# A change to a kernel

A Trainium2 kernel in raw Bass. Each change is traced through the code before it is run; then its result is given, and at the end why.

## The inputs

From the reference program:

~~~python
D_MODEL = 1024
BATCH = 1
SEQ = 256
DEPTH = 2
DEC_BATCH = 8
DEC_SEQ = 1
PAST_LEN = 2048
PAGE_SIZE = 128
D_A = D_MODEL // 2
H_A = 4
DK_A = D_A // H_A
DV_A = D_A // H_A
D_B = D_MODEL // 2
NB_B = 4
BS_B = D_B // NB_B
CONV_W = 4
RG_C = 8.0
H_C = 4
D_C = D_MODEL // 2
DK_C_TOT = D_MODEL // 4
DK_C = DK_C_TOT // H_C
DV_C = D_C // H_C
GATE_RANK = 16
GLA_TAU = 16.0
CHUNK = 64
FFN_DIM = 2816
N_SUB = 3
EPS = 1e-6
IN_SPLITS = (D_A, D_A, D_A, D_A, D_B, D_B, DK_C_TOT, DK_C_TOT, D_C, D_C, GATE_RANK, D_MODEL, D_MODEL, D_MODEL)
N_IN = sum(IN_SPLITS)
kernel_name = 'hybrid_hgrn2_rglru_gla_macaron_adaln_step'
_drawn_inputs = setup_inputs
def setup_inputs(seed: int = 0) -> dict:
    key = jax.random.key(seed)
    ks = iter(jax.random.split(key, 40))
    nrm = lambda shape, s: s * jax.random.normal(next(ks), shape, jnp.float32)
    a0 = jax.random.uniform(next(ks), (DEPTH, D_B), jnp.float32, minval=0.9, maxval=0.999)
    return {
        'x_prompt': nrm((BATCH, SEQ, D_MODEL), 1.0),
        'x_sample': nrm((DEC_BATCH, DEC_SEQ, D_MODEL), 1.0),
        'c_prompt': nrm((BATCH, D_MODEL), 1.0),
        'c_sample': nrm((DEC_BATCH, D_MODEL), 1.0),
        'state_hgrn': nrm((DEPTH, DEC_BATCH, H_A, DK_A, DV_A), 1.0),
        'state_conv': nrm((DEPTH, DEC_BATCH, CONV_W - 1, D_B), 1.0),
        'state_rglru': nrm((DEPTH, DEC_BATCH, D_B), 0.5),
        'state_gla': nrm((DEPTH, DEC_BATCH, H_C, DK_C, DV_C), 1.0),
        'w_ada': nrm((DEPTH, D_MODEL, N_SUB * 3 * D_MODEL), D_MODEL ** -0.5),
        'b_ada': nrm((DEPTH, N_SUB * 3 * D_MODEL), 0.02),
        'norm_gain': 1.0 + nrm((DEPTH, N_SUB, D_MODEL), 0.02),
        'w_ffn_in': nrm((DEPTH, 2, D_MODEL, 2 * FFN_DIM), D_MODEL ** -0.5),
        'w_ffn_out': nrm((DEPTH, 2, FFN_DIM, D_MODEL), FFN_DIM ** -0.5),
        'w_in': nrm((DEPTH, D_MODEL, N_IN), D_MODEL ** -0.5),
        'hgrn_lb_logits': nrm((DEPTH, D_A), 0.1),
        'hgrn_norm': 1.0 + nrm((DEPTH, DV_A), 0.02),
        'conv_w': nrm((DEPTH, CONV_W, D_B), CONV_W ** -0.5),
        'conv_b': nrm((DEPTH, D_B), 0.02),
        'rg_wa': nrm((DEPTH, NB_B, BS_B, BS_B), BS_B ** -0.5),
        'rg_ba': nrm((DEPTH, D_B), 0.02),
        'rg_wx': nrm((DEPTH, NB_B, BS_B, BS_B), BS_B ** -0.5),
        'rg_bx': nrm((DEPTH, D_B), 0.02),
        'rg_lambda': jnp.log(a0) - jnp.log1p(-a0),
        'gla_w_alpha': nrm((DEPTH, GATE_RANK, DK_C_TOT), GATE_RANK ** -0.5),
        'gla_b_alpha': nrm((DEPTH, DK_C_TOT), 0.02),
        'gla_norm': 1.0 + nrm((DEPTH, DV_C), 0.02),
        'w_br_a': nrm((DEPTH, D_A, D_MODEL), D_A ** -0.5),
        'w_br_b': nrm((DEPTH, D_B, D_MODEL), D_B ** -0.5),
        'w_br_c': nrm((DEPTH, D_C, D_MODEL), D_C ** -0.5),
        'w_out': nrm((DEPTH, D_MODEL, D_MODEL), D_MODEL ** -0.5),
        'final_norm': 1.0 + nrm((D_MODEL,), 0.02),
    }
def setup_inputs(seed=0):
    import zlib
    import numpy as np
    out = dict(_drawn_inputs(seed))
    spreads = {}
    factors = {'hgrn_norm': 4.955,
     'conv_b': 2.745,
     'rg_ba': 8.0,
     'rg_bx': 7.784,
     'gla_b_alpha': 4.283,
     'gla_norm': 5.151,
     'final_norm': 2.765}
    for name, (base, spread) in spreads.items():
        noise = np.random.default_rng([zlib.crc32(name.encode()), seed]).standard_normal(out[name].shape)
        drawn = base * np.exp(spread * noise) if base else spread * noise
        out[name] = __import__('jax').numpy.asarray(drawn.astype(out[name].dtype))
    for name, factor in factors.items():
        out[name] = (out[name] * factor).astype(out[name].dtype)
    return out
~~~

## The kernel

This version passes the check below. Parts that the changes do not touch are left out, as marked.

~~~python
import concourse.bass as bass
from concourse import mybir
from contextlib import ExitStack
F = mybir.dt.float32
FR = mybir.dt.float32r
I32 = mybir.dt.int32
ACT = mybir.ActivationFunctionType
ALU = mybir.AluOpType
P = 128
D = 1024
KT = D // P
T, NB = 256, 8
NT = T + NB
NL = 2
FFN = 2816
FT = FFN // P
H = 4
EPS = 1e-6
SLOTS, RAW, LOOK, UC = 4, 6, 3, 1024
WARM = 10
U_IN, U_OUT, U_MIX = 2 * FT, 3 * KT, 84
OUT_K = (8, 8, 6)
BASE = {}
_at = 0
for _name, _n in (("in0", U_IN), ("out0", U_OUT), ("mix", U_MIX), ("in1", U_IN), ("out1", U_OUT)):
    BASE[_name] = _at
    _at += _n
UNITS = _at
ADA_BLOCKS = [(0, 0), (0, 1)]
ADA_FIRST = {}
def plan_ada():
    for l in range(NL):
        for stage, places, blocks in (
                ("in0", (7, 17, 27, 37), [(l, 2), (l, 3)]),
                ("out0", (7, 15), [(l, 4)]),
                ("mix", (10, 22, 34, 46, 60, 70), [(l, 5), (l, 6), (l, 7)]),
                ("in1", (7, 17, 27, 37), [(l, 8), (l + 1, 0)]),
                ("out1", (7, 15), [(l + 1, 1)])):
            blocks = [b for b in blocks if b[0] < NL]
            for n, place in enumerate(places[:2 * len(blocks)]):
                ADA_FIRST[(l, stage, place)] = 8 * len(ADA_BLOCKS) + 4 * n
            ADA_BLOCKS.extend(blocks)
plan_ada()
def ada_done(l, stage, place):
    n = ADA_FIRST.get((l, stage, place))
    return None if n is None or n % 8 == 0 else n // 8
def load_order():
    out = [("a", n) for n in range(4)] + [("m", n) for n in range(LOOK)] + [("a", n) for n in range(4, 16)]
    for l in range(NL):
        for stage, count in (("in0", U_IN), ("out0", U_OUT), ("mix", U_MIX), ("in1", U_IN), ("out1", U_OUT)):
            for k in range(count):
                n = l * UNITS + BASE[stage] + k
                if n >= LOOK:
                    out.append(("m", n))
                if (l, stage, k) in ADA_FIRST:
                    out += [("a", ADA_FIRST[(l, stage, k)] + i) for i in range(4)]
    return out
LOADS = load_order()
LOAD_AT = {load: c for c, load in enumerate(LOADS)}
HEAD = dict(sq=0, ms=1, weigh=1, root=1, inverse=1, spread=2, scaled=2, high=3, low=3)
HEAD_AT = dict(A=59, C=67)
C_AQ, C_AF, C_AI, C_AG, C_BX, C_BG = 0, 512, 1024, 1536, 2048, 2560
C_CQ, C_CK, C_CV, C_CG, C_CA, C_MA, C_MB, C_MC = 3072, 3328, 3584, 4096, 4608, 4624, 5648, 6672
def mixer_units():
    out = []
    for kind, n in (("f", 4), ("q", 4), ("i", 4)):
        out += [("in", kind, j) for j in range(n)]
    out += [("ca", "ca", 0), ("ca", "ca", 1)]
    for kind, n in (("cq", 2), ("ck", 2), ("cv", 4), ("bx", 4), ("bg", 4)):
        out += [("in", kind, j) for j in range(n)]
    out += [("rg", "wa", 0), ("rg", "wx", 0)]
    for kind, n in (("cg", 4), ("ag", 4), ("ma", 8)):
        out += [("in", kind, j) for j in range(n)]
    for j in range(4):
        out += [("in", "mb", 2 * j), ("in", "mb", 2 * j + 1), ("br", "b", j)]
    out += [("in", "mc", j) for j in range(4)]
    out += [("br", "a", j) for j in range(4)]
    out += [("in", "mc", j) for j in range(4, 8)]
    out += [("br", "c", j) for j in range(4)]
    out += [("out", "o", j) for j in range(8)]
    return out
MIX = mixer_units()
assert len(MIX) == U_MIX
COLS = dict(f=C_AF, q=C_AQ, i=C_AI, cq=C_CQ, ck=C_CK, cv=C_CV, bx=C_BX, bg=C_BG, cg=C_CG, ag=C_AG,
            ma=C_MA, mb=C_MB, mc=C_MC)
BY_ACT = {"f", "bx", "bg", "wa", "wx", "ma", "mb", "mc"}
def mixer_groups():
    out = []
    for u, (kind, what, j) in enumerate(MIX):
        e = "A" if what in BY_ACT else "V"
        if kind in ("in", "out"):
            out.append((e, what, j, u))
        elif kind == "ca" and j == 1:
            out.append((e, what, 0, u))
        elif kind == "rg":
            out += [(e, what, n, u) for n in range(4)]
        elif kind == "br":
            out += [(e, "br" + what, 2 * j + n, u) for n in range(2)]
    return out
MG = mixer_groups()
GI = {(what, j): n for n, (_, what, j, _) in enumerate(MG)}
EV_IN, EV_OUT, EV_MIX = "AV" * FT, "V" * KT, "".join(g[0] for g in MG)
EV = EV_IN + EV_OUT + EV_MIX + EV_IN + EV_OUT
G_BASE = {"in0": 0, "out0": 2 * FT, "mix": 2 * FT + KT, "in1": 2 * FT + KT + len(MG),
          "out1": 4 * FT + KT + len(MG)}
EV_TOT = {e: EV.count(e) for e in "AV"}
def ev_count(e, g):
    return EV[:g].count(e)
SCRATCH = 4096
PC = dict(gain=0, convw=24, convb=40, rba=44, rbx=48, lam=52, glab=56, hnorm=58, gnorm=59, lb=60,
          fnorm=68, bada=76, L1=148, l1m=152, oml=156, nsp=160)
NPAR = 164
LEVELS = [0, 1, 2, 4, 8, 16, 32, 64, 128]
PE_LV = {"A": [16 + 4 * i for i in range(9)], "C": [25 + 3 * i for i in range(9)]}
BATCHES = [("A", 0), ("A", 1), ("A", 2), ("A", 3), ("C", 0), ("C", 1)]
def trunk(nc, x_prompt, x_sample, c_prompt, c_sample, state_hgrn, state_conv, state_rglru, state_gla,
          w_ada, b_ada, norm_gain, w_ffn_in, w_ffn_out, w_in, hgrn_lb_logits, hgrn_norm, conv_w,
          conv_b, rg_wa, rg_ba, rg_wx, rg_bx, rg_lambda, gla_w_alpha, gla_b_alpha, gla_norm, w_br_a,
          w_br_b, w_br_c, w_out, final_norm, y_p, y_s, hg_p, hg_s, cv_p, cv_s, rl_p, rl_s, gl_p, gl_s):
    ctx = ExitStack()
    with ctx:
        def sem(name):
            return ctx.enter_context(nc.semaphore(name))
        def sb(name, shape, dt=F, c=ctx):
            return c.enter_context(nc.sbuf_tensor(name, shape, dt))
        raw = sb("raw", [P, RAW, UC])
        whi = sb("whi", [P, SLOTS, UC], FR)
        wlo = sb("wlo", [P, SLOTS, UC], FR)
        x = sb("x", [P, KT, NT])
        hH = sb("hH", [P, KT, NT], FR)
        hL = sb("hL", [P, KT, NT], FR)
        tmp = sb("tmp", [P, KT, NT])
        mod = sb("mod", [P, 72, 9])
        Gs = sb("Gs", [P, KT, 9])
        gate = sb("gate", [P, KT, 9])
        par_all = sb("par_all", [P, NL, NPAR])
        cst = sb("cst", [P, KT, 32])
        ident = sb("ident", [P, P])
        ones = sb("ones", [P, T])
        mask = sb("mask", [P, 8, P])
        rstd = sb("rstd", [P, 1, NT])
        t8 = sb("t8", [P, KT, NB])
        epst = sb("epst", [P, 1])
        scrap = sb("scrap", [P, 1])
        adaT = sb("adaT", [P, 2 * P])
        onecol = sb("onecol", [P, 2 * H - 1])
        sc = {"A": sb("scA", [P, H, 384]), "C": sb("scC", [P, H, 384])}
        VTA = sb("VTA", [P, 2, 512])
        st = sb("st", [P, 2, NB, P])
        vblk1 = sb("vblk1", [40, NB * P])
        sTs = sb("sTs", [40, 2, 512])
        wal = sb("wal", [16, 256])
        tail = sb("tail", [P, 4, 20])
        cbuf = sb("cbuf", [P, 4, 32])
        fS = sb("fS", [P, 6, NB])
        with ExitStack() as c0:
            stage = sb("stage", [P, 2, D], c=c0)
            xc = sb("xc", [16, 2, D], c=c0)
            rows = sb("rows", [P, 4, P], c=c0)
            setup_t = sb("setup_t", [P, 8, 16], c=c0)
        with ExitStack() as c1:
            hidH = sb("hidH", [P, FT, NT], FR, c=c1)
            hidL = sb("hidL", [P, FT, NT], FR, c=c1)
            sil = sb("sil", [P, 2, NT], c=c1)
            hid = sb("hid", [P, 2, NT], c=c1)
        c2 = ctx.enter_context(ExitStack())
        yH = sb("yH", [P, 12, NT], FR, c=c2)
        yL = sb("yL", [P, 12, NT], FR, c=c2)
        B = {"A": sb("bA", [P, 4, NT], c=c2), "C": sb("bC", [P, 2, NT], c=c2)}
        Q = {"A": sb("qA", [P, 4, NT], c=c2), "C": sb("qC", [P, 2, NT], c=c2)}
        K = {"A": sb("kA", [P, 4, NT], c=c2), "C": sb("kC", [P, 2, NT], c=c2)}
        V = {"A": sb("vA", [P, 4, NT], c=c2), "C": sb("vC", [P, 4, NT], c=c2)}
        GT = {"A": sb("gA", [P, 4, NT], c=c2), "C": sb("gC", [P, 4, NT], c=c2)}
        ca = sb("ca", [16, NT], c=c2)
        XB = sb("XB", [P, 8, NT], c=c2)
        X = {"A": sb("xA", [P, 2, 4, NT], c=c2), "C": sb("xC", [P, 2, 2, NT], c=c2)}
        sg = sb("sg", [P, 2, NT], c=c2)
        flat = lambda t_: t_[:, :, :].rearrange("p k t -> p (k t)")
        O = {"A": Q["A"], "C": V["C"]}
        VT = {"A": VTA, "C": flat(V["A"])[:, 0:D].rearrange("p (t n) -> p t n", t=2)}
        KTT = flat(K["A"])[:, 0:D].rearrange("p (t n) -> p t n", t=2)
# ... lines 182 to 185 left out
        BK = [ctx.enter_context(nc.psum_tensor(f"bank{i}", [P, 512], F)) for i in range(8)]
        AUX = BK[4:]
# ... lines 188 to 192 left out
        PER = {}
        S = {}
        def event(name, per=1):
            S[name], PER[name] = sem(name), per
# ... lines 197 to 233 left out
        def wait(eng, name, L, i=0):
            eng.wait_ge(S[name], L * PER[name] + i + 1)
        def bc(ap, shape):
            return ap.broadcast_to(shape)
        def unit(L, stage, k):
            return L * UNITS + BASE[stage] + k
        def raw_of(kind, n):
            return LOAD_AT[(kind, n)] % RAW
        def has_landed(eng, kind, n):
            c = LOAD_AT[(kind, n)]
            eng.wait_ge(landed[c % RAW], (c // RAW + 1) * 16)
        def load(sp, kind, n, dst, src):
            c = LOAD_AT[(kind, n)]
            if c >= RAW:
                was, m = LOADS[c - RAW]
                if was == "m":
                    sp.wait_ge(lo_done, m + 1 + SLOTS)
                else:
                    sp.wait_ge(S["ada_used"], m + 1)
            sp.dma_start(dst, src).then_inc(landed[c % RAW], 16)
        def cols_of(n):
            n %= UNITS
            for stage in ("out0", "out1"):
                if BASE[stage] <= n < BASE[stage] + U_OUT:
                    return OUT_K[(n - BASE[stage]) % 3] * P
            if BASE["mix"] <= n < BASE["mix"] + U_MIX:
                return 512 if MIX[n - BASE["mix"]][0] in ("ca", "rg") else UC
            return UC
        def split_hi(act, n):
            if n >= NL * UNITS:
                return
            s, r, w = n % SLOTS, raw_of("m", n), cols_of(n)
            has_landed(act, "m", n)
            act.wait_ge(unit_done, n + 1)
            nc.scalar.activation(whi[:, s, 0:w], raw[:, r, 0:w], ACT.Copy).then_inc(hi_done, 1)
        def split_lo(dve, n):
            if n >= NL * UNITS:
                return
            s, r, w = n % SLOTS, raw_of("m", n), cols_of(n)
            dve.wait_ge(hi_done, n + 1)
            nc.vector.tensor_tensor(wlo[:, s, 0:w], raw[:, r, 0:w], whi[:, s, 0:w].bitcast(F),
                                    ALU.subtract).then_inc(lo_done, 1)
        def unit_ready(pe, n):
            pe.wait_ge(lo_done, n + 1 + SLOTS)
        def unit_used(eng, n):
            eng.wait_ge(unit_done, n + 1 + SLOTS)
        def before_stage(eng, L, stage):
            b = G_BASE[stage]
            for e in "AV":
                if L * EV_TOT[e] + ev_count(e, b):
                    eng.wait_ge(evac[e], L * EV_TOT[e] + ev_count(e, b))
        def group_done(eng, L, stage, g):
            g += G_BASE[stage]
            e = EV[g]
            eng.wait_ge(evac[e], L * EV_TOT[e] + ev_count(e, g + 1))
        def mm3(out, s, col, rh, rl, start, stop):
            a, b = whi[:, s, col:col + P], wlo[:, s, col:col + P]
            nc.tensor.matmul(out, a, rh, start=start, stop=False)
            nc.tensor.matmul(out, a, rl, start=False, stop=False)
            return nc.tensor.matmul(out, b, rh, start=False, stop=stop)
        def st_in_count(i):
            return 16 * (i // 2 + 1 + (1 if i >= 4 else 0))
        def evacuated(eng, L, what, j):
            group_done(eng, L, "mix", GI[(what, j)])
        def in_mix(b):
            return ADA_BLOCKS[b][1] in (5, 6, 7)
        def ada_bank(b):
            return BK[3] if in_mix(b) else AUX[b % 2]
        ADA_BEFORE = [max((p_ for p_ in range(b) if in_mix(p_) == in_mix(b) and (in_mix(b) or p_ % 2 == b % 2)),
                          default=None) for b in range(len(ADA_BLOCKS))]
        row_src = []
        for l in range(NL):
            row_src.append([
                (PC["gain"], norm_gain[l].rearrange("s (k p) -> (s k) p", p=P)),
                (PC["convw"], conv_w[l].rearrange("j (k p) -> (j k) p", p=P)),
                (PC["convb"], conv_b[l].rearrange("(k p) -> k p", p=P)),
                (PC["rba"], rg_ba[l].rearrange("(k p) -> k p", p=P)),
                (PC["rbx"], rg_bx[l].rearrange("(k p) -> k p", p=P)),
                (PC["lam"], rg_lambda[l].rearrange("(k p) -> k p", p=P)),
                (PC["glab"], gla_b_alpha[l].rearrange("(k p) -> k p", p=P)),
                (PC["hnorm"], hgrn_norm[l:l + 1, :]),
                (PC["gnorm"], gla_norm[l:l + 1, :]),
                (PC["lb"], hgrn_lb_logits.rearrange("l (k p) -> (l k) p", p=P)),
                (PC["fnorm"], final_norm.rearrange("(k p) -> k p", p=P)),
            ])
        N_ROWS = sum(len(r) for r in row_src) + NL
        block = ctx.enter_context(nc.Block())
        @block.sync
        def _(sp):
            r3 = lambda ap, k: ap.rearrange("p (k n) -> p k n", k=k)
            def ada_load(n):
                l, k = ADA_BLOCKS[n // 8]
                kt = n % 8
                load(sp, "a", n, raw[:, raw_of("a", n)], w_ada[l, kt * P:(kt + 1) * P, k * D:(k + 1) * D])
            def in_load(L, f, k):
                n = unit(L, f"in{f}", k)
                col = k // 2 * P + (k % 2) * FFN
                load(sp, "m", n, r3(raw[:, raw_of("m", n)], KT),
                     w_ffn_in[L, f, :, col:col + P].rearrange("(k p) n -> p k n", p=P))
            def out_load(L, f, k):
                n = unit(L, f"out{f}", k)
                t, part = k // 3, k % 3
                src = w_ffn_out[L, f, part * 8 * P:(part * 8 + OUT_K[part]) * P, t * P:(t + 1) * P]
                load(sp, "m", n, r3(raw[:, raw_of("m", n), 0:OUT_K[part] * P], OUT_K[part]),
                     src.rearrange("(k p) n -> p k n", p=P))
            def mix_load(L, u):
                kind, what, j = MIX[u]
                n = unit(L, "mix", u)
                s = raw_of("m", n)
                if kind == "in":
                    c = COLS[what] + j * P
                    dst, src = r3(raw[:, s], KT), w_in[L, :, c:c + P]
                elif kind == "ca":
                    dst, src = r3(raw[:, s, 0:512], 4), w_in[L, j * 512:(j + 1) * 512, C_CA:C_CA + P]
                elif kind == "rg":
                    w = rg_wa if what == "wa" else rg_wx
                    load(sp, "m", n, r3(raw[:, s, 0:512], 4), w[L].rearrange("n k j -> k n j"))
                    return
                elif kind == "br":
                    w = {"a": w_br_a, "b": w_br_b, "c": w_br_c}[what]
                    dst, src = r3(raw[:, s], 4), w[L, :, j * 256:(j + 1) * 256]
                else:
                    dst, src = r3(raw[:, s], KT), w_out[L, :, j * P:(j + 1) * P]
                load(sp, "m", n, dst, src.rearrange("(k p) n -> p k n", p=P))
            for kind, n in LOADS:
                if kind == "a":
                    ada_load(n)
                    continue
                L, k = n // UNITS, n % UNITS
                if k < BASE["out0"]:
                    in_load(L, 0, k)
                elif k < BASE["mix"]:
                    out_load(L, 0, k - BASE["out0"])
                elif k < BASE["in1"]:
                    mix_load(L, k - BASE["mix"])
                elif k < BASE["out1"]:
                    in_load(L, 1, k - BASE["in1"])
                else:
                    out_load(L, 1, k - BASE["out1"])
        @block.tensor
        def _(pe):
            mm, tr = nc.tensor.matmul, nc.tensor.transpose
            pe.sem_inc(unit_done, SLOTS)
            pe.wait_ge(set_pool, 2)
            pe.wait_ge(set_load[2], 48)
            for k in range(KT):
                last = tr(AUX[2][:, k * 9:k * 9 + 9], xc[0:9, 1, k * P:(k + 1) * P], ident[0:9, 0:9])
            last.then_inc(set_pe, 1)
            pe.wait_ge(set_load[1], 32)
            for t in range(2):
                for k in range(KT):
                    last = tr(BK[2 * t + k // 4][:, (k % 4) * P:(k % 4 + 1) * P],
                              stage[:, t, k * P:(k + 1) * P], ident[:, :])
            last.then_inc(set_pe, 1)
            for k in range(KT):
                last = tr(AUX[3][:, k * 8:k * 8 + 8], xc[0:8, 0, k * P:(k + 1) * P], ident[0:8, 0:8])
            last.then_inc(set_pe, 1)
            pe.wait_ge(set_dve, 1)
            def ada_units(n0, count):
                for n in range(n0, n0 + count):
                    b, kt = n // 8, n % 8
                    ps = ada_bank(b)
                    if kt == 0 and ADA_BEFORE[b] is not None:
                        wait(pe, "ada_turned", 0, ADA_BEFORE[b])
                    has_landed(pe, "a", n)
                    src = raw[:, raw_of("a", n), :].rearrange("p (b j i) -> p j b i", j=4, i=32)
                    for j in range(4):
                        last = mm(ps[32 * j:32 * j + 32, 0:256].rearrange("p (b i) -> p b i", i=32),
                                  cst[:, kt], src[:, j], start=(kt == 0), stop=(kt == KT - 1))
                    last.then_inc(S["ada_used"], 1)
            def ada_group(L, stage, k):
                n = ADA_FIRST.get((L, stage, k))
                if n is not None:
                    ada_units(n, 4)
            def add_squares(L, sub, k):
                wait(pe, "sq_ready", L, sub * KT + k)
                last = mm(AUX[3][:, 0:NT], ones[:, 0:P], tmp[:, k], start=(k == 0), stop=(k == KT - 1))
                if k == KT - 1:
                    last.then_inc(S["ms_done"], 1)
            def keep_warm(n):
                for _ in range(n):
                    mm(AUX[2][:, 0:T], ones[:, 0:P], ones[:, :], start=True, stop=True)
            def ffn(L, f):
                si, so = f"in{f}", f"out{f}"
                before_stage(pe, L, si)
                if f == 1:
                    wait(pe, "tail_evac", L)
                    wait(pe, "ada_turned", 0, ADA_BLOCKS.index((L, 7)))
                for k in range(U_IN):
                    n = unit(L, si, k)
                    unit_ready(pe, n)
                    if k >= 4:
                        group_done(pe, L, si, k - 4)
                    for kt in range(KT):
                        if k == 0 and kt % 2 == 0:
                            wait(pe, "h_lo", L, f * 8 + kt // 2)
                        last = mm3(BK[k % 4][:, 0:NT], n % SLOTS, kt * P, hH[:, kt], hL[:, kt], kt == 0, kt == KT - 1)
                    last.then_inc(unit_done, 1)
                    ada_group(L, si, k)
                for k in range(U_OUT):
                    n = unit(L, so, k)
                    t, part = k // 3, k % 3
                    unit_ready(pe, n)
                    if k < 3:
                        wait(pe, "hid_lo", L, f * FT + (7, 15, FT - 1)[k])
                    if part == 0:
                        group_done(pe, L, *((so, t - 4) if t >= 4 else (si, U_IN - 4 + t)))
                    for i in range(OUT_K[part]):
                        kt = part * 8 + i
                        last = mm3(BK[t % 4][:, 0:NT], n % SLOTS, i * P, hidH[:, kt], hidL[:, kt],
                                   kt == 0, kt == FT - 1)
                    last.then_inc(unit_done, 1)
                    if part == 1 and t >= 1:
                        add_squares(L, 2 * f + 1, t - 1)
                    ada_group(L, so, k)
                add_squares(L, 2 * f + 1, KT - 1)
                keep_warm(WARM)
            def level(L, br, li):
                m = LEVELS[li]
                base = 0 if br == "A" else 2
                if m:
                    wait(pe, br + "_mul", L, li - 1)
                if li:
                    wait(pe, br + "_sc", L, li - 1)
                for tile in range(2):
                    if m == 128 and tile == 1:
                        continue
                    for h in range(H):
                        if br == "A":
                            sel_ = lambda t_, h=h: t_[:, h]
                        else:
                            sel_ = lambda t_, h=h: t_[64 * (h % 2):64 * (h % 2) + 64, h // 2]
                        if m == 0:
                            k_, q_ = sel_(K[br]), sel_(Q[br])
                        else:
                            k_ = q_ = sel_(X[br][:, li % 2])
                        s0 = tile * P
                        t0 = P if m == 128 else tile * P
                        bank, col = (tile, h * P) if br == "A" else (h % 2, (h // 2 * 2 + tile) * P)
                        out, q_ = AUX[base + bank][:, col:col + P], q_[:, t0:t0 + P]
                        if 0 < m < P:
                            out, q_ = (v_.rearrange("p (n two m) -> p n two m", two=2, m=m)[:, :, 1]
                                       for v_ in (out, q_))
                        last = mm(out, k_[:, s0:s0 + P], q_, start=True, stop=True)
                last.then_inc(S[br + "_mm"], 1)
            def values_T(L, br):
                base = 0 if br == "A" else 2
                for t in range(2):
                    for h in range(H):
                        last = tr(AUX[base + t][:, h * P:(h + 1) * P], V[br][:, h, t * P:(t + 1) * P], ident[:, :])
                last.then_inc(S[br + "_vT"], 1)
            def sample_T(L, n):
                src = (K["A"], V["A"], K["C"], V["C"])[n]
                if n >= 1:
                    wait(pe, "sTe", L, n - 1)
                for h in range(2 if n == 2 else 4):
                    last = tr(AUX[3][0:NB, h * P:(h + 1) * P], src[:, h, T:NT], ident[:, :])
                last.then_inc(S["sT"], 1)
            def outputs(L, br):
                wait(pe, br + "_sc", L, 8)
                wait(pe, br + "_vTe", L)
                for h in range(H):
                    o = AUX[h // 2][:, (h % 2) * T:(h % 2 + 1) * T]
                    v0, v1 = (VT[br][:, t, h * P:(h + 1) * P] for t in range(2))
                    mm(o, v0, sc[br][:, h, 0:T], start=True, stop=False)
                    last = mm(o[:, P:T], v1, sc[br][:, h, T:T + P], start=False, stop=True)
                last.then_inc(S[br + "_o"], 1)
            def kend_T(L, br):
                wait(pe, br + "_kend", L)
                for t in range(2):
                    for h in range(4 if br == "A" else 2):
                        last = tr(AUX[2 + t][:, h * P:(h + 1) * P], X[br][:, 1, h, t * P:(t + 1) * P], ident[:, :])
                last.then_inc(S[br + "_kT"], 1)
            def final_state(L, br):
                wait(pe, br + "_kTe", L)
                dk = P if br == "A" else 64
                for h in range(H):
                    for t in range(2):
                        last = mm(AUX[2][0:dk, h * P:(h + 1) * P], KTT[:, t, h * dk:(h + 1) * dk],
                                  VT[br][:, t, h * P:(h + 1) * P], start=(t == 0), stop=(t == 1))
                last.then_inc(S[br + "_S"], 1)
            def sample_kv(L, i):
                br, j = BATCHES[i]
                wait(pe, "sTe", L, 3)
                if i == 0:
                    wait(pe, "A_oe", L)
                if i == 4:
                    wait(pe, "C_oe", L)
                if i not in (0, 4):
# ... lines 523 to 536 left out
            def sample_o(L, i):
# ... lines 538 to 544 left out
                for e in range(1 if br == "A" else 2):
                    for b in range(NB):
                        if br == "A":
                            w, q_, h = st[:, i % 2, b], Q["A"][:, j, T + b:T + b + 1], j
                        else:
                            r = slice(64 * e, 64 * e + 64)
                            w, q_, h = st[r, i % 2, b], Q["C"][r, j, T + b:T + b + 1], 2 * j + e
                        bank = 3 if br == "A" or e == 0 else 2
                        last = mm(AUX[bank][:, h * NB + b:h * NB + b + 1], w, q_, start=True, stop=True)
                last.then_inc(S["so"], 1)
            def head_ms(L, br):
                wait(pe, br + "_sq", L)
                wait(pe, br + "_Se", L)
                for h in range(H):
                    last = mm(AUX[0][0:H, 0:NT], onecol[:, H - 1 - h:2 * H - 1 - h], X["A"][:, 0, h],
                              start=(h == 0), stop=(h == H - 1))
                last.then_inc(S[br + "_ms"], 1)
            def head_spread(L, br):
                wait(pe, br + "_rec", L)
                for h in range(H):
                    last = mm(AUX[h][:, 0:NT], bc(ident[0:H, h:h + 1], [H, P]), X["A"][0:H, 1, 0], start=True, stop=True)
                last.then_inc(S[br + "_spread"], 1)
            def mixer(L):
                g = [0]
                def take_bank():
                    if g[0] == 0:
                        before_stage(pe, L, "mix")
                    if g[0] >= 3:
                        group_done(pe, L, "mix", g[0] - 3)
                    g[0] += 1
                    return BK[(g[0] - 1) % 3][:, 0:NT]
                pe.wait_ge(rows_in, (L + 1) * 32)
                for j in range(4):
                    tr(AUX[0][:, j * 32:j * 32 + 24], crow[:, j * P:(j + 1) * P], ident[0:24, 0:24])
                    last = tr(AUX[0][:, j * 32 + 24:j * 32 + 32], hrow[:, j * P:(j + 1) * P], ident[0:8, 0:8])
                last.then_inc(S["rowsT"], 1)
                for u, (kind, what, j) in enumerate(MIX):
                    n = unit(L, "mix", u)
                    s = n % SLOTS
                    unit_ready(pe, n)
# ... lines 585 to 681 left out
                    if u == 75:
# ... lines 683 to 685 left out
                        last.then_inc(S["tailT"], 1)
                    ada_group(L, "mix", u)
                add_squares(L, 2, KT - 2)
                add_squares(L, 2, KT - 1)
                keep_warm(WARM)
            ada_units(0, 4)
            pe.wait_ge(set_load[0], 16 * N_ROWS)
            for j in range(NL):
                tr(AUX[2][:, 80 + j * 76:80 + (j + 1) * 76], rows[0:76, j, :], ident[0:76, 0:76])
            for j in range(NL):
                last = tr(AUX[2][:, 240 + j * 72:240 + (j + 1) * 72], rows[0:72, 2 + j, :], ident[0:72, 0:72])
            last.then_inc(set_pe, 1)
            ada_units(4, 4)
            pe.wait_ge(set_pool, 3)
            for k in range(KT):
                add_squares(0, 0, k)
            ada_units(8, 8)
            pe.wait_ge(set_dve, 2)
            keep_warm(WARM)
            for L in range(NL):
                ffn(L, 0)
                mixer(L)
# ... lines 708 to 717 left out
        def level_views(br, li):
            m = LEVELS[li]
            r = lambda t_: t_.rearrange("p h (n two m) -> p h n two m", two=2, m=m)
            b = r(B[br][:, :, 0:T])
            e = r(X[br][:, li % 2, :, 0:T])
            shape = [P, 4 if br == "A" else 2, T // (2 * m), m]
            ref = bc(b[:, :, :, 0, m - 1:m], shape)
            return m, r, b, e, ref
        @block.gpsimd
        def _(pool):
# ... lines 728 to 745 left out
            def pm_(ins):
                ins.then_inc(set_mask, 1)
                n_mask[0] += 1
                pool.wait_ge(set_mask, n_mask[0])
# ... lines 750 to 756 left out
            def args(L, br, li):
                m, r, b, e, ref = level_views(br, li)
                if li >= 3:
                    wait(pool, br + "_mm", L, li - 2)
                g.tensor_tensor(e[:, :, :, 1], b[:, :, :, 1], ref, ALU.subtract)
                g.tensor_tensor(e[:, :, :, 0], ref, b[:, :, :, 0], ALU.subtract).then_inc(S[br + "_arg"], 1)
            def kend_args(L, br):
                wait(pool, br + "_mm", L, 7)
                n = 4 if br == "A" else 2
                g.tensor_tensor(X[br][:, 1, :, 0:T], bc(B[br][:, :, T - 1:T], [P, n, T]), B[br][:, :, 0:T],
                                ALU.subtract).then_inc(S[br + "_kearg"], 1)
            def st_load(L, i):
                br, j = BATCHES[i]
                if i >= 2:
                    wait(pool, "so", L, i - 2)
                    pool.wait_ge(st_out[i % 2], L * 48 + (i // 2) * 16)
                if br == "A":
                    src = state_hgrn[L:L + 1, :, j].rearrange("o b d v -> d (o b) v")
                    g.dma_start(st[:, i % 2], src).then_inc(st_in[i % 2], 16)
                else:
                    src = state_gla[L:L + 1, :, 2 * j:2 * j + 2].rearrange("o b e d v -> e d (o b) v")
                    for e in range(2):
                        g.dma_start(st[64 * e:64 * e + 64, i % 2], src[e]).then_inc(st_in[i % 2], 16)
            def st_store(L, i):
                br, j = BATCHES[i]
                wait(pool, "st_new", L, i)
                if br == "A":
                    dst = hg_s[L:L + 1, :, j].rearrange("o b d v -> d (o b) v")
                else:
                    dst = gl_s[L:L + 1, :, 2 * j:2 * j + 2].rearrange("o b e d v -> (e d) (o b) v")
                g.dma_start(dst, st[:, i % 2]).then_inc(st_out[i % 2], 16)
            def v_blocks(L, n):
                r0, h = (0, n) if n < 4 else (32, n - 4)
                if n == 0:
                    wait(pool, "sTe", L, 3)
                    wait(pool, "A_kearg", L)
                if n >= 2:
                    wait(pool, "kv", L, {2: 0, 3: 1, 4: 2, 5: 3, 6: 4, 7: 4}[n])
                g.tensor_tensor(vblk[n % 2][r0:r0 + NB].rearrange("p (b v) -> p b v", b=NB),
                                bc(sTs[r0:r0 + NB, 1:2, h * P:(h + 1) * P], [NB, NB, P]),
                                bc(ident[r0:r0 + NB, r0:r0 + NB].rearrange("p (b o) -> p b o", o=1), [NB, NB, P]),
                                ALU.mult).then_inc(S["vblk"], 1)
            def mixer(L):
# ... lines 800 to 808 left out
                wait(pool, "A_cum", L)
                order = sorted([(p, br, li) for br in "AC" for li, p in enumerate(PE_LV[br]) if li])
                for n, (p, br, li) in enumerate(order):
                    if br == "C" and li == 1:
                        wait(pool, "C_cum", L)
# ... lines 814 to 837 left out
                g.dma_start(rl_s[lx].rearrange("o b d -> (o b) d"), crow[12:20, 0:512]).then_inc(stored, 16)
            for L in range(NL):
                mixer(L)
            for i in range(2):
                pool.wait_ge(st_out[i], NL * 48)
            pool.wait_ge(fin_out, NL * 32)
            pool.wait_ge(stored, NL * 64)
            pool.wait_ge(direct, NL * 16)
        @block.scalar
        def _(act):
            def a(out, in_, func, **k):
                return nc.scalar.activation(out, in_, func, **k)
            act.dma_start(xc[0:1, 1, :], c_prompt).then_inc(set_load[2], 16)
            act.dma_start(xc[1:9, 1, :], c_sample).then_inc(set_load[2], 16)
            act.dma_start(xc[0:8, 0, :], x_sample[:, 0, :]).then_inc(set_load[2], 16)
            for t in range(2):
                act.dma_start(stage[:, t, :], x_prompt[0, t * P:(t + 1) * P, :]).then_inc(set_load[1], 16)
            for l in range(NL):
                for row, src in row_src[l]:
                    act.dma_start(rows[row:row + src.shape[0], l, :], src).then_inc(set_load[0], 16)
# ... lines 858 to 872 left out
            def A_(ins):
                ins.then_inc(act_seq, 1)
                seq[0] += 1
            def own(L):
                act.wait_ge(act_seq, seq[0])
            def square(L, i):
                wait(act, "x_ready", L, i)
                a(tmp[:, i % KT], x[:, i % KT], ACT.Square).then_inc(S["sq_ready"], 1)
            def load_sqrt(L):
                a(scrap[:, :], epst[:, :], ACT.Sqrt)
            def root(L, sub):
                wait(act, "ms_done", L, sub)
                a(rstd[:, 0], AUX[3][:, 0:NT], ACT.Sqrt, bias=epst[:, 0:1], scale=1.0 / D)\
                    .then_inc(S["root_done"], 1)
            def apply_norm(L, sub):
                def high(p_):
                    wait(act, "h_p", L, sub * 4 + p_)
                    if p_ == 0:
                        wait(act, "h_s", L, sub)
                    a(hH[:, 2 * p_:2 * p_ + 2], tmp[:, 2 * p_:2 * p_ + 2], ACT.Copy).then_inc(S["h_hi"], 1)
# ... lines 893 to 903 left out
            def ffn(L, f):
# ... lines 905 to 908 left out
                a(scrap[:, :], epst[:, :], ACT.Silu)
                for k in range(U_IN):
                    n, pair = unit(L, si, k), k // 2
                    if k % 2 == 0:
                        unit_used(act, n)
                        a(sil[:, pair % 2], BK[k % 4][:, 0:NT], ACT.Silu).then_inc(evac["A"], 1)
                        split_hi(act, n + LOOK)
                    else:
                        split_hi(act, n + LOOK)
                        group_done(act, L, si, k)
                        a(hidH[:, pair], hid[:, pair % 2], ACT.Copy).then_inc(S["hid_hi"], 1)
                load_sqrt(L)
                for k in range(U_OUT):
                    split_hi(act, unit(L, so, k) + LOOK)
                    if k % 3 == 0 and k:
                        square(L, (2 * f + 1) * KT + k // 3 - 1)
                square(L, (2 * f + 1) * KT + KT - 1)
                if (L, f) != (NL - 1, 1):
                    l, sub = (L, 1) if f == 0 else (L + 1, 0)
                    root(l, sub)
                    apply_norm(l, sub)
            def mixer(L):
                z, x0, x1, kk = B["A"], X["A"][:, 0], X["A"][:, 1], K["A"]
                EVAC = {
# ... lines 933 to 938 left out
                for u, (kind, what, j) in enumerate(MIX):
                    n_unit = unit(L, "mix", u)
                    split_hi(act, n_unit + LOOK)
                    for n, (e, w, t, ug) in enumerate(MG):
                        if ug != u or e != "A":
                            continue
                        if w in ("wa", "wx"):
# ... lines 946 to 1032 left out
                    O_SCALE = {"A": 0.5, "C": 1.0}
# ... lines 1034 to 1082 left out
                apply_norm(L, 2)
            for k in range(LOOK):
                split_hi(act, k)
            root(0, 0)
            apply_norm(0, 0)
            for L in range(NL):
                ffn(L, 0)
                mixer(L)
                ffn(L, 1)
            act.sem_inc(fin_act, 1)
            wait(act, "ms_done", NL, 0)
            a(rstd[:, 0], AUX[3][:, 0:NT], ACT.Sqrt, bias=epst[:, 0:1], scale=1.0 / D).then_inc(fin_act, 1)
            act.wait_ge(fin_pe, 1)
            for t in range(2):
                for half in range(2):
                    last = a(stage[:, t, half * 512:(half + 1) * 512], BK[2 * t + half][:, :], ACT.Copy)
                last.then_inc(fin_act, 1)
                act.wait_ge(fin_act, 3 + t)
                act.dma_start(y_p[0, t * P:(t + 1) * P, :], stage[:, t, :]).then_inc(y_out, 16)
            act.wait_ge(fin_dve, 2)
            act.dma_start(y_s[:, 0, :], xc[0:NB, 0, :]).then_inc(y_out, 16)
            act.wait_ge(y_out, 48)
        @block.vector
        def _(dve):
# ... lines 1107 to 1109 left out
            def neg_abs(out, in_):
                return v.scalar_tensor_tensor(out, in_, -1.0, in_, ALU.mult, ALU.min)
            dve.sem_inc(lo_done, SLOTS)
            n0 = [0]
            def st_(ins):
                ins.then_inc(dve_set, 1)
                n0[0] += 1
                dve.wait_ge(dve_set, n0[0])
# ... lines 1118 to 1136 left out
            s4 = lambda k: setup_t[:, k, 0:4]
            s8 = lambda k: setup_t[:, k:k + NL, 0:4]
            logits = par_all[:, 0, PC["lb"]:PC["lb"] + 4 * NL].rearrange("p (l n) -> p l n", l=NL)
            st_(tt(s4(2), logits[:, 0], logits[:, 1], ALU.max))
            st_(tt(s8(0), logits, bc(setup_t[:, 2:3, 0:4], [P, NL, 4]), ALU.subtract))
            st_(neg_abs(s8(4), both("lam")))
            dve.sem_inc(set_dve, 1)
            dve.wait_ge(set_act, 2)
            st_(tt(s4(2), s4(0), s4(1), ALU.add))
            st_(v.reciprocal(s4(2), s4(2)))
            st_(tt(s8(0), s8(0), bc(setup_t[:, 2:3, 0:4], [P, NL, 4]), ALU.mult))
            st_(tt(s4(3), s4(0), s4(1), ALU.add))
            st_(tt(s4(1), s4(3), s4(0), ALU.subtract))
# ... lines 1150 to 1167 left out
            def V_(ins):
                ins.then_inc(dve_seq, 1)
                seq[0] += 1
            def own(L):
                dve.wait_ge(dve_seq, seq[0])
            def to_mod(b):
                wait(dve, "ada_used", 0, 8 * b + 7)
                if b:
                    wait(dve, "mod_ready", 0, b - 1)
                v.transpose(adaT[:, :], ada_bank(b)[:, 0:256]).then_inc(S["ada_turned"], 1)
                wait(dve, "ada_turned", 0, b)
                l, k = ADA_BLOCKS[b]
                c0_ = PC["bada"] + 8 * k
                tt(mod[:, 8 * k:8 * k + 8], adaT[:, :].rearrange("p (t r) -> p t r", r=32)[:, :, 0:9],
                   bc(par_all[:, l, c0_:c0_ + 8].rearrange("p (t o) -> p t o", o=1), [P, 8, 9]), ALU.add)\
                    .then_inc(S["mod_ready"], 1)
            def ada_ends(L, stage, place):
                b = ada_done(L, stage, place)
                if b is None:
                    return
                to_mod(b)
                l, k = ADA_BLOCKS[b]
                wait(dve, "mod_ready", 0, b)
                if k % 3 == 1:
                    gains(l, k // 3)
                if k % 3 == 2:
                    gates(l, k // 3)
            def gains(L, sub):
                gain = par_all[:, L, PC["gain"] + sub * 8:PC["gain"] + sub * 8 + 8].rearrange("p (k o) -> p k o", o=1)
                v.scalar_tensor_tensor(Gs[:, :, :], mod[:, sub * 24 + 8:sub * 24 + 16, :], 1.0,
                                       bc(gain, [P, KT, 9]), ALU.add, ALU.mult).then_inc(S["G_ready"], 1)
            def gates(L, sub):
                V_(v.tensor_single_scalar(gate[:, :, :], mod[:, sub * 24 + 16:sub * 24 + 24, :], 0.5, ALU.mult))
            def scale_samples(L, sub):
                own(L)
                wait(dve, "G_ready", L, sub)
                V_(tt(tmp[:, :, T:NT], tmp[:, :, T:NT], Gs[:, :, 1:9], ALU.mult))
                own(L)
                tt(tmp[:, :, T:NT], tmp[:, :, T:NT], mod[:, sub * 24:sub * 24 + 8, 1:9], ALU.add)\
                    .then_inc(S["h_s"], 1)
            def normed(L, sub, samples=True):
                wait(dve, "root_done", L, sub)
                V_(v.reciprocal(rstd[:, 0], rstd[:, 0]))
                own(L)
                V_(tt(tmp[:, :, T:NT], x[:, :, T:NT], bc(rstd[:, :, T:NT], [P, KT, NB]), ALU.mult))
                for p_ in range(4):
                    k = slice(2 * p_, 2 * p_ + 2)
                    tt(tmp[:, k, 0:T], x[:, k, 0:T], bc(rstd[:, :, 0:T], [P, 2, T]), ALU.mult)\
                        .then_inc(S["xn_ready"], 1)
                    if p_ == 0 and samples:
                        scale_samples(L, sub)
            def low(L, sub):
                for p_ in range(4):
                    k = slice(2 * p_, 2 * p_ + 2)
                    wait(dve, "h_hi", L, sub * 4 + p_)
                    tt(hL[:, k], tmp[:, k], hH[:, k].bitcast(F), ALU.subtract).then_inc(S["h_lo"], 1)
            def add_tile(L, ps, t):
                V_(tt(t8[:, t], ps[:, T:NT], gate[:, t, 1:9], ALU.mult))
                v.scalar_tensor_tensor(x[:, t, 0:T], ps[:, 0:T], gate[:, t, 0:1], x[:, t, 0:T], ALU.mult, ALU.add)\
                    .then_inc(evac["V"], 1)
                own(L)
                tt(x[:, t, T:NT], x[:, t, T:NT], t8[:, t], ALU.add).then_inc(S["x_ready"], 1)
            def ffn(L, f):
                si, so = f"in{f}", f"out{f}"
                if f == 1:
                    dve.wait_ge(stored, (L + 1) * 64)
                    dve.wait_ge(fin_out, (L + 1) * 32)
                for k in range(U_IN):
                    n, pair = unit(L, si, k), k // 2
                    split_lo(dve, n + LOOK)
                    if k % 2 == 1:
                        unit_used(dve, n)
# ... lines 1240 to 1245 left out
                own(L)
                for k in range(U_OUT):
                    n = unit(L, so, k)
                    split_lo(dve, n + LOOK)
                    if k % 3 == 2:
                        unit_used(dve, n)
                        add_tile(L, BK[k // 3 % 4], k // 3)
                    ada_ends(L, so, k - 2)
                if (L, f) != (NL - 1, 1):
                    l, sub = (L, 1) if f == 0 else (L + 1, 0)
                    normed(l, sub)
                    low(l, sub)
            def mixer(L):
# ... lines 1259 to 1262 left out
                def conv_tiles(lo_, hi_):
                    for d in range(1, 4):
                        own(L)
                        for j in range(lo_, hi_):
                            w = pcol("convw", (3 - d) * 4 + j)
                            V_(v.scalar_tensor_tensor(cv[:, j, d:T], bx[:, j, 0:T - d], w, cv[:, j, d:T],
                                                      ALU.mult, ALU.add))
                            buf = cbuf[:, j, 0:24].rearrange("p (b i) -> p b i", i=3)[:, :, 3 - d]
                            V_(v.scalar_tensor_tensor(cv[:, j, T:NT], buf, w, cv[:, j, T:NT],
                                                      ALU.mult, ALU.add))
                def multiply(br, li):
                    m, r, b, e, ref = level_views(br, li)
                    wait(dve, br + "_exp", L, li - 1)
                    tt(e[:, :, :, 1], e[:, :, :, 1], r(Q[br][:, :, 0:T])[:, :, :, 1], ALU.mult)
                    tt(e[:, :, :, 0], e[:, :, :, 0], r(K[br][:, :, 0:T])[:, :, :, 0], ALU.mult)\
                        .then_inc(S[br + "_mul"], 1)
                def keep(br, li):
                    m = LEVELS[li]
                    wait(dve, br + "_mm", L, li)
                    if br == "C":
# ... lines 1283 to 1291 left out
                        last.then_inc(S["C_sc"], 1)
                        return
                    ps = lambda t: AUX[t][:, :].rearrange("p (h t) -> p h t", h=4)
                    if m == 128:
# ... lines 1296 to 1300 left out
                    last.then_inc(S[br + "_sc"], 1)
                for u, (kind, what, j) in enumerate(MIX):
                    n_unit = unit(L, "mix", u)
                    split_lo(dve, n_unit + LOOK)
                    for n, (e, w, t, ug) in enumerate(MG):
                        if ug != u or e != "V":
                            continue
                        unit_used(dve, n_unit)
# ... lines 1309 to 1354 left out
                    if u == 8:
                        wait(dve, "A_k", L)
                        for h in range(H):
                            last = v.tensor_scalar(kk[:, h], kk[:, h], pcol("oml", h), None, ALU.mult)
                            V_(ts(x1[:, h], x0[:, h], pcol("l1m", h), pcol("L1", h), ALU.add, ALU.subtract))
                            V_(ts(z[:, h], x0[:, h], pcol("l1m", h), pcol("L1", h), ALU.add, ALU.max))
# ... lines 1361 to 1374 left out
                    if u == 15:
                        wait(dve, "C_alpha", L)
                        for jj in range(2):
                            V_(v.tensor_scalar(zc[:, jj, 0:T], AUX[2][:, jj * 256:jj * 256 + 256],
                                               pcol("glab", jj), None, ALU.add))
                            last = v.tensor_scalar(zc[:, jj, T:NT], AUX[3][:, jj * 8:jj * 8 + 8],
                                                   pcol("glab", jj), None, ALU.add)
                        last.then_inc(S["C_z"], 1)
                        wait(dve, "C_z", L)
# ... lines 1384 to 1391 left out
                    if u == 18:
# ... lines 1393 to 1397 left out
                        last.then_inc(S["C_cum"], 1)
                    for n, uu in enumerate((16, 17, 19, 23)):
                        if u == uu:
                            wait(dve, "sT", L, n)
# ... lines 1402 to 1467 left out
                    if u == 62:
# ... lines 1469 to 1471 left out
                        last.then_inc(S["C_kTe"], 1)
                    for i, uu in enumerate((54, 55, 56, 57, 64, 65)):
                        if u == uu:
                            wait(dve, "kv", L, i)
# ... lines 1476 to 1507 left out
                    if u == 76:
                        wait(dve, "tailT", L)
                        v.tensor_copy(crow[0:20, 0:512], AUX[0][0:20, :]).then_inc(S["tail_evac"], 1)
                    ada_ends(L, "mix", u - 2)
                own(L)
                normed(L, 2)
                low(L, 2)
            for k in range(LOOK):
                split_lo(dve, k)
            normed(0, 0, samples=False)
# ... lines 1518 to 1522 left out
            low(0, 0)
            for L in range(NL):
                ffn(L, 0)
                mixer(L)
# ... lines 1527 to 1536 left out
_INS = ['x_prompt', 'x_sample', 'c_prompt', 'c_sample', 'state_hgrn', 'state_conv', 'state_rglru', 'state_gla',
# ... lines 1538 to 1540 left out
_OUTS = [(1, T, D), (NB, 1, D), (NL, 1, 4, 128, 128), (NL, NB, 4, 128, 128), (NL, 1, 3, 512), (NL, NB, 3, 512),
         (NL, 1, 512), (NL, NB, 512), (NL, 1, 4, 64, 128), (NL, NB, 4, 64, 128)]
def kernel(**inputs):
    import numpy as _np
# ... lines 1545 to 1548 left out
    for name in _INS:
        a = _np.ascontiguousarray(inputs[name])
        arrays[f"in_{name}"] = a
        args.append(nc.dram_tensor(f"in_{name}", a.shape, mybir.dt.from_np(a.dtype), kind="ExternalInput").ap())
    for i, shape in enumerate(_OUTS):
        args.append(nc.dram_tensor(f"out_{i}", shape, F, kind="ExternalOutput").ap())
    trunk(nc, *args)
    r = _run(nc, [arrays], core_ids=[0])
    return tuple(r.results[0][f"out_{i}"] for i in range(len(_OUTS)))
~~~

## The check

Each version is built for the chip and then run in the instruction-level simulator with its race detector on. The run must end, and the outputs must be finite and agree with the reference within bounds. A version can fail by a data race, a semaphore race, a deadlock, NaN or inf, wrong values, a read of memory that it has not written, or a refusal by the build. The simulator fills memory that was never written with NaN and refuses most reads of bytes that still belong to an earlier tile. The race detector takes semaphore waits and drains, with what follows from them, as order. Queue order serves between TensorE's matmuls and transposes, except in the row-tile case below; on another engine it does not order a compute instruction's write after an earlier compute instruction's read, whatever the distance. It also counts as data races, when nothing orders them, two engines on one PSUM bank and 32-partition quadrant, reads included; two matmuls from different row tiles of one tiling mode into one bank and quadrant; and two Pool instructions in which different Q7 cores both read or both write the same 16 partitions, the cores being counted from each operand's start partition. A wait on an engine's compute instruction covers its earlier compute instructions. Most reads of SBUF or PSUM bytes last written under another tensor's name are refused, padding included.

## Change 1, to the kernel above

~~~diff
--- before.py
+++ after.py
@@ -31,19 +31,19 @@
 def plan_ada():
     for l in range(NL):
         for stage, places, blocks in (
-                ("in0", (7, 17, 27, 37), [(l, 2), (l, 3)]),
-                ("out0", (7, 15), [(l, 4)]),
-                ("mix", (10, 22, 34, 46, 60, 70), [(l, 5), (l, 6), (l, 7)]),
-                ("in1", (7, 17, 27, 37), [(l, 8), (l + 1, 0)]),
-                ("out1", (7, 15), [(l + 1, 1)])):
+                ("in0", (12, 32), [(l, 2), (l, 3)]),
+                ("out0", (11,), [(l, 4)]),
+                ("mix", (16, 40, 66), [(l, 5), (l, 6), (l, 7)]),
+                ("in1", (12, 32), [(l, 8), (l + 1, 0)]),
+                ("out1", (11,), [(l + 1, 1)])):
             blocks = [b for b in blocks if b[0] < NL]
-            for n, place in enumerate(places[:2 * len(blocks)]):
-                ADA_FIRST[(l, stage, place)] = 8 * len(ADA_BLOCKS) + 4 * n
+            for n, place in enumerate(places[:len(blocks)]):
+                ADA_FIRST[(l, stage, place)] = 8 * len(ADA_BLOCKS) + 8 * n
             ADA_BLOCKS.extend(blocks)
 plan_ada()
 def ada_done(l, stage, place):
     n = ADA_FIRST.get((l, stage, place))
-    return None if n is None or n % 8 == 0 else n // 8
+    return None if n is None else n // 8
 def load_order():
     out = [("a", n) for n in range(4)] + [("m", n) for n in range(LOOK)] + [("a", n) for n in range(4, 16)]
     for l in range(NL):
@@ -53,7 +53,7 @@
                 if n >= LOOK:
                     out.append(("m", n))
                 if (l, stage, k) in ADA_FIRST:
-                    out += [("a", ADA_FIRST[(l, stage, k)] + i) for i in range(4)]
+                    out += [("a", ADA_FIRST[(l, stage, k)] + i) for i in range(8)]
     return out
 LOADS = load_order()
 LOAD_AT = {load: c for c, load in enumerate(LOADS)}
@@ -404,7 +404,7 @@
             def ada_group(L, stage, k):
                 n = ADA_FIRST.get((L, stage, k))
                 if n is not None:
-                    ada_units(n, 4)
+                    ada_units(n, 8)
             def add_squares(L, sub, k):
                 wait(pe, "sq_ready", L, sub * KT + k)
                 last = mm(AUX[3][:, 0:NT], ones[:, 0:P], tmp[:, k], start=(k == 0), stop=(k == KT - 1))
~~~

### Trace

**Step 1. The hunks in order.**
- `plan_ada`: places per stage are halved (in 12, 32; out 11; mix 16, 40, 66). Each place now starts a whole block of 8 units: `8 * len(ADA_BLOCKS) + 8 * n`. It touches `ADA_FIRST` and the order of `raw` slots.
- `ada_done`: returns `n // 8` for every place. It touches the DVE's `to_mod` calls and `ada_turned`, `mod_ready`.
- `load_order`: 8 `("a", …)` loads follow the unit at a place, instead of 4. It touches `LOADS`, `LOAD_AT`, the `raw` slots and `landed`.
- `ada_group`: PE runs `ada_units(n, 8)` after the unit. It touches `ada_used`, AUX[0], AUX[1] and BK[3].

**Step 2. Block numbering and coverage.** `ADA_BLOCKS` starts with 2 entries. For l=0: (0,2) is b=2, n=16 at in0 place 12. (0,3) is b=3, n=24 at place 32. (0,4) is b=4, n=32 at out0 place 11. Mix has b=5, 6, 7 with n=40, 48, 56. In1 has b=8, 9, and out1 has b=10. For l=1, `b[0] < NL` drops (2,0) and (2,1), and `places[:len(blocks)]` then drops in1's 32 and out1's 11. Every unit 16 and up is loaded and used once, in increasing n. `ada_done` gives n//8 = b, and `ada_ends(L, so, k - 2)` reaches place 11 at k=13, below 24. The numbering agrees.

**Step 3. Accumulation and banks of `ada_units`.** With n a multiple of 8, one call runs kt 0 to 7, with `start=(kt == 0)` and `stop=(kt == KT - 1)`. The whole group is now contiguous on PE, where it used to be in two halves. Banks are still `ada_bank(b)`, and kt=0 still waits `ada_turned` of `ADA_BEFORE[b]`. Nothing new is written.

**Step 4. Does the 6-slot `raw` ring allow a run of 8 ada loads?** `load` number c waits until load c−6 is consumed: for "m" on `lo_done`, for "a" on `ada_used`, which PE increments. Write a place at unit k as m(k), a0…a7, m(k+1). Then a6 waits for a0 used and a7 for a1 used. SP issues in order, so m(k+1) is issued only after PE has begun the ada group, hence after PE has finished unit k. With 4 loads, m(k+1) had waited for the split of m(k−1), and the first "m" to wait on `ada_used` was m(k+3).

PE itself can consume a0 and so free a6, so the eight units do not block one another. The question is what ACT and DVE hold back meanwhile. ACT at unit j calls `split_hi(j + LOOK)`, LOOK=3, which waits `has_landed`. It needs m(k+1) at unit k−2, so ACT stops there until PE finishes unit k. DVE's `split_lo` waits `hi_done` and stops at unit k−2 too. PE must therefore get through units k−1 and k with nothing that ACT or DVE do after their split at unit k−2.

**Step 5. in0, place 12.** ACT at unit 10 (even) does `unit_used`, the Silu evacuation of BK[2], then `split_hi(13)` and stops. DVE stops at `split_lo(13)` of unit 10, having done unit 9's part as far as it is printed. PE unit 11 waits `group_done` of 7, and unit 12 that of 8; both were evacuated earlier. `unit_ready(12)` needs the split made at unit 9, which is done. PE finishes unit 12, runs a16 to a23, and m13 is freed. Place 32 has the same parity and the same counts: ACT stops at 30 after its evacuation, and PE 32 needs group 28. The stage does not lock on its printed lines (part of DVE's loop is left out).

**Step 6. out0, place 11, with load numbers.** The first 19 loads are c=0…18. m3 is c=19, m12 is 28, a16…a23 are 29…36, m13 is 37. m32 is 56, a24…a31 are 57…64, m33 is 65, m43 is 75. Out0 unit k is m(44+k): k=0 at c=76, k=11 (m55) at c=87. Then a32…a39 are c=88…95, and m56 (k=12) is c=96.

a32…a37 (c=88…93) wait for c=82…87, which are m50…m55, through `lo_done`. m55 is split at k=8, so these issue. a38 is c=94 and waits for c=88, that is `sp.wait_ge(S["ada_used"], m + 1)` with m=32, value 33. SP stops there until PE has run a32 after unit k=11.

ACT at k=9 in `ffn`:
`split_hi(act, unit(L, so, k) + LOOK)` comes first, for m(53+3)=m56. `has_landed` waits for c=96, which SP has not issued.
Then `if k % 3 == 0 and k: square(L, (2 * f + 1) * KT + k // 3 - 1)`. At k=9 this is square number 8+2, behind the blocked split on the same queue.

PE at k=10: t=3, part=1. `unit_ready` holds, its 8 matmul triples run, then `if part == 1 and t >= 1: add_squares(L, 2 * f + 1, t - 1)` runs with t−1=2. It does `wait(pe, "sq_ready", L, sub * KT + k)`, index 1*8+2, exactly the square that ACT has not issued. PE reaches this before unit 11 and so before `ada_group(0, "out0", 11)`.

**Step 7. Does anything break the circle?** `sq_ready` has a printed increment only in ACT's `square`, and squares up to index 8+1 came at k=3 and k=6. The wait is the monotone `wait_ge`, so index 8+2 needs one more. a32's `ada_used` comes only from PE's `ada_units`. m56 is loaded only by SP, in `LOADS` order. The ring is: PE k=10 waits for ACT's square, ACT waits for m56 landed, SP waits for `ada_used` 33, and PE gives that after k=11. No other engine feeds any link. In the old plan (place 7, four loads) the first load held by `ada_used` was k=10's, split at k=7, after the square at k=6 and with no square pending before PE's unit 7 ends. So the circle is new.

**Step 8. The mix places, briefly.** Place 66 is a "br" unit of kind a. Units 64 to 67 give two groups each, evacuated by DVE, since `what` is "a" and not in `BY_ACT`. DVE at 64 first does `split_lo` of unit 67, which is behind the ada loads of place 66. PE's `take_bank` for the second group of unit 65 waits for `g[0] - 3`, the first group of unit 64, which DVE has not evacuated. That is a second circle (the br lines of PE are left out, but `take_bank` has three banks). At place 40, levels A 6 and C 5 need `_sc` and `_mul` from left-out lines, so nothing is claimed there.

**Step 9. Other failure kinds.** No new operand, dtype or buffer appears, and no space changes. Slot reuse still waits on `ada_used` or `lo_done`, so no race is seen before the stop.

**Step 10. Weighing.** The circle of step 6 is made of in-order queues and plain waits, holds on every schedule, and comes in layer 0's first out stage, before the mix one. The forecast is that the run stops there with PE, ACT and SP waiting on each other, and DVE behind `hi_done`.

Verdict before the run: it deadlocks (chance of passing: 2 in 100).

### Result

The version deadlocked.

~~~text
DeadlockException: Deadlock detected!
simulate(): machine quiescent with 48 timeline(s) still parked — deadlock:
  core 0 I-14278: parked on SemWait { wait: SyncWait { sync_type: semaphore, id: 125, ant_name: Some("x_ready"), wait_mode: sem_ge_imm, wait_value: Some(16), wait_reg: None }, receive_overhead_ns: 8 }
  core 0 I-14833: parked on SemWait { wait: SyncWait { sync_type: semaphore, id: 100, ant_name: Some("landed0"), wait_mode: sem_ge_imm, wait_value: Some(272), wait_reg: None }, receive_overhead_ns: 4 }
  core 0 I-17380: parked on SemWait { wait: SyncWait { sync_type: semaphore, id: 106, ant_name: Some("hi_done"), wait_mode: sem_ge_imm, wait_value: Some(57), wait_reg: None }, receive_overhead_ns: 7 }
  core 0 I-235: parked on SemWait { wait: SyncWait { sync_type: semaphore, id: 111, ant_name: Some("ada_used"), wait_mode: sem_ge_imm, wait_value: Some(33), wait_reg: None }, receive_overhead_ns: 0 }
[cut]
~~~

## Trying a fix

Step 6 found this circle. `ada_used` 33 is SP at a38; `landed0` 272 is load 96, ACT's m56; `hi_done` 57 is DVE's m56. `x_ready` 16 belongs to no printed blocked line of the circle, and the list is cut. The loads must enter later, which also cures step 8's place 66.

~~~diff
--- before.py
+++ after.py
@@ -53,6 +53,6 @@
                 if n >= LOOK:
                     out.append(("m", n))
-                if (l, stage, k) in ADA_FIRST:
-                    out += [("a", ADA_FIRST[(l, stage, k)] + i) for i in range(8)]
+                if (l, stage, k - LOOK) in ADA_FIRST:
+                    out += [("a", ADA_FIRST[(l, stage, k - LOOK)] + i) for i in range(8)]
     return out
 LOADS = load_order()
~~~

The eight loads now follow m(k+3), so ACT and DVE finish unit k before a split needs m(k+4), which waits for a2's use. In out0 the square at k=9 is free. The sixth load waits for `split_lo` of m(k+3), at DVE unit k, which needs only PE work through k in printed lines. Places 16, 40 and 66 keep some risk in left-out mixer lines, where a level or a sample step may wait further ahead. Chance of passing: 84 in 100.

The patched version passed the check.

The run confirms that no stage stops, so the mixer risk named in the forecast did not occur; the patched version was not run on a chip. The patch cures the fault with one lookup and keeps all places and whole blocks. It gives up some load lead: ada loads now queue behind m(k+1) to m(k+3), and the sixth waits for the split of m(k+3). A place within `LOOK` units of a stage's end would lose its loads.

## Why change 1 failed

The deciding rule comes from the code: `SP` issues `LOADS` in order over six slots, so one load that waits for PE's use of a slot holds back each load queued behind it.

In the first kernel four loads at place 7 left the blocked split at k=7, after the square of k=6 that PE needs before the ada group of unit 7. A chip would hang too; the Trainium skill lists unsatisfiable semaphore waits as a cause of hangs.

The trace in hindsight. Step 6 decided it, and its load numbers hold. The messages show the waits of SP, ACT and DVE. PE's wait for `sq_ready` is not among the lines shown, as the list is cut, and it follows from the printed code.

Step 5's doubt is settled: the run got past both in0 places of layer 0. Step 8's second circle, at mix place 66, was not run in the failing version and rested partly on left-out PE lines. Its unit and bank counts hold. The patched version does not have it: the loads of mix units 67 to 69 precede the ada loads, so DVE can be held by them only from unit 67 on, after evacuating units 64 and 65. Step 8 left place 40 open; the failing run did not reach it, and the patched version passes with it. The `x_ready` 16 waiter was not forecast; no printed line identifies it.

To carry over. When one queue issues loads for several consumers over one ring, find the first load that waits for a use that a consumer makes late in its own order. Then check that this consumer, before that use, needs nothing which the other engines issue behind their wait for that load or for one queued after it.
